# A change to a kernel

A Trainium2 kernel in Tile. Each change is traced through the code before it is run; then its result is given, and at the end why.

## The inputs

From the reference program:

~~~python
D_MODEL = 1024
BATCH = 1
SEQ = 1024
DEPTH = 1
DILATED_PATTERNS = ((128, 1), (512, 4), (2048, 16))
N_GROUPS = len(DILATED_PATTERNS)
HEADS_PER_GROUP = 4
N_HEADS_A = N_GROUPS * HEADS_PER_GROUP
HEAD_DIM = 128
QKV_WIDTH = N_HEADS_A * HEAD_DIM
ATTN_OUT = HEADS_PER_GROUP * HEAD_DIM
CONV_DIM = D_MODEL
CONV_WIDTH = 31
D_FF = 2816
FFN_CONV_WIDTH = 3
N_BUCKETS = 32
MAX_DISTANCE = 2048
IN_WIDTH = 3 * QKV_WIDTH + 2 * CONV_DIM + 2 * D_MODEL
RMS_EPS = 1e-6
LN_EPS = 1e-5
NEG_INF = -1e30
kernel_name = "hybrid_dilated_attn_conformer_convffn"
_drawn_inputs = setup_inputs
def setup_inputs(seed: int = 0) -> dict:
    key = jax.random.key(seed)
    ks = jax.random.split(key, 24)
    f32 = jnp.float32
    nrm = lambda k, shape, scale: jax.random.normal(k, shape, f32) * scale
    gain = lambda k, shape: 1.0 + 0.05 * jax.random.normal(k, shape, f32)
    return {
        "x": jax.random.normal(ks[0], (BATCH, SEQ, D_MODEL), f32),
        "w_in": nrm(ks[1], (DEPTH, D_MODEL, IN_WIDTH), D_MODEL ** -0.5),
        "b_gate": nrm(ks[2], (DEPTH, 2 * D_MODEL), 0.02),
        "rel_bias": nrm(ks[3], (N_BUCKETS, N_HEADS_A), 0.5),
        "w_attn_out": nrm(ks[4], (DEPTH, ATTN_OUT, D_MODEL), ATTN_OUT ** -0.5),
        "conv_dw_w": nrm(ks[5], (DEPTH, CONV_WIDTH, CONV_DIM), CONV_WIDTH ** -0.5),
        "conv_dw_b": nrm(ks[6], (DEPTH, CONV_DIM), 0.02),
        "conv_ln_g": gain(ks[7], (DEPTH, CONV_DIM)),
        "conv_ln_b": nrm(ks[8], (DEPTH, CONV_DIM), 0.02),
        "conv_pw_w": nrm(ks[9], (DEPTH, CONV_DIM, D_MODEL), CONV_DIM ** -0.5),
        "w_out": nrm(ks[10], (DEPTH, D_MODEL, D_MODEL), D_MODEL ** -0.5),
        "norm_mix_pre": gain(ks[11], (DEPTH, D_MODEL)),
        "norm_mix_post": gain(ks[12], (DEPTH, D_MODEL)),
        "norm_ffn_pre": gain(ks[13], (DEPTH, D_MODEL)),
        "norm_ffn_post": gain(ks[14], (DEPTH, D_MODEL)),
        "w_up": nrm(ks[15], (DEPTH, D_MODEL, 2 * D_FF), D_MODEL ** -0.5),
        "ffn_conv_w": nrm(ks[16], (DEPTH, FFN_CONV_WIDTH, 2 * D_FF), FFN_CONV_WIDTH ** -0.5),
        "ffn_conv_b": nrm(ks[17], (DEPTH, 2 * D_FF), 0.02),
        "w_down": nrm(ks[18], (DEPTH, D_FF, D_MODEL), D_FF ** -0.5),
    }
def setup_inputs(seed=0):
    import zlib
    import numpy as np
    out = dict(_drawn_inputs(seed))
    spreads = {}
    factors = {'b_gate': 8.0, 'conv_ln_b': 3.492, 'ffn_conv_b': 3.476}
    for name, (base, spread) in spreads.items():
        noise = np.random.default_rng([zlib.crc32(name.encode()), seed]).standard_normal(out[name].shape)
        drawn = base * np.exp(spread * noise) if base else spread * noise
        out[name] = __import__('jax').numpy.asarray(drawn.astype(out[name].dtype))
    for name, factor in factors.items():
        out[name] = (out[name] * factor).astype(out[name].dtype)
    return out
~~~

## The kernel

This version passes the check below. Parts that the changes do not touch are left out, as marked.

~~~python
import math
from contextlib import ExitStack
import numpy as np
import concourse.bass as bass
import concourse.tile as tile
from concourse import mybir
from concourse.masks import make_identity
from concourse._compat import with_exitstack
F32 = mybir.dt.float32
F32R = mybir.dt.float32r
I32 = mybir.dt.int32
AF = mybir.ActivationFunctionType
ALU = mybir.AluOpType
AX = mybir.AxisListType
P = 128
S = 1024
D = 1024
KC = D // P
NT = S // P
NH = 4
HD = 128
DFF = 2816
NF = DFF // P
TAPS = 31
RMS_EPS = 1e-6
# ... lines 26 to 32 left out
BCOLS = 1024
# ... lines 34 to 39 left out
    sel = np.zeros((33, BCOLS), np.float32)
    sel[32] = MASK
# ... lines 42 to 57 left out
        first = n == 0 if g == 0 else n % 2 == 0 if g == 1 else True
# ... lines 59 to 64 left out
def trunk_kernel(ctx: ExitStack, tc: tile.TileContext, a, out):
    nc = tc.nc
    PSUM = bass.MemoryType.PSUM
    const = ctx.enter_context(tc.tile_pool(name="const", bufs=1))
    wpool = ctx.enter_context(tc.tile_pool(name="wpool", bufs=1))
    dpool = ctx.enter_context(tc.tile_pool(name="dpool", bufs=32))
    psum = ctx.enter_context(tc.tile_pool(name="psum", bufs=1, space=PSUM))
    dram = ctx.enter_context(tc.tile_pool(name="dram", bufs=1, space=bass.MemoryType.DRAM))
    def pp_tile():
        return psum.tile([P, S], F32, tag="pp", name="pp", bufs=2)
    banks = [0]
    def ps_tile(shape=(P, 512), tag=None):
        if tag is None:
            tag = ("ps", "pt", "ps", "po")[banks[0] % 4]
            banks[0] += 1
        return psum.tile(list(shape), F32, tag=tag, name=tag, bufs=2 if tag == "ps" else 1)
    n_tiles = [0]
    def dt(dtype=F32, shape=(P, S)):
        n_tiles[0] += 1
        return dpool.tile(list(shape), dtype, tag="d", name=f"d{n_tiles[0]}", uniquify=True)
    def f(ap):
        return ap.bitcast(F32)
    ident = const.tile([P, P], F32, name="ident")
    make_identity(nc, ident)
    mix_g = const.tile([P, KC], F32, name="mix_g")
    ffn_g = const.tile([P, KC], F32, name="ffn_g")
    conv_w = const.tile([P, KC, TAPS], F32, name="conv_w")
    conv_b = const.tile([P, KC], F32, name="conv_b")
    gate_b = const.tile([P, 2 * KC], F32, name="gate_b")
# ... lines 94 to 105 stand in the diff
        t = pool.tile([P, n], F32, tag=f"{tag}t", name=f"{tag}t", bufs=2)
        nc.vector.tensor_scalar(h, ss, scale, eps, op0=ALU.mult, op1=ALU.add)
        nc.vector.tensor_scalar(t.bitcast(I32), h.bitcast(I32), 1, None, op0=ALU.logical_shift_right)
        nc.vector.tensor_scalar(y.bitcast(I32), t.bitcast(I32), -1.0, float(0x5F3759DF - (1 << 31)),
                                op0=ALU.mult, op1=ALU.add)
        nc.vector.tensor_scalar(h, h, 0.5, None, op0=ALU.mult)
        for _ in range(3):
            if n == 1:
                nc.vector.scalar_tensor_tensor(t, y, h, y, op0=ALU.mult, op1=ALU.mult)
            else:
                nc.vector.tensor_mul(t, y, y)
                nc.vector.tensor_mul(t, t, h)
            nc.vector.scalar_tensor_tensor(y, t, 1.5, y, op0=ALU.subtract, op1=ALU.mult)
        return y
    def transposed(rows, parts, gain, tag=None):
        n = len(rows)
        for k in range(KC):
            pt = ps_tile((P, n, P), tag)
            for t in range(n):
                nc.tensor.transpose(pt[:, t, :], rows[t][:, k * P:(k + 1) * P], ident)
            pt = pt.rearrange("p a b -> p (a b)")
            hi, lo = parts(k)
            nc.scalar.activation(hi, pt, AF.Copy, scale=gain[:, k:k + 1])
            nc.vector.scalar_tensor_tensor(lo, pt, gain[:, k:k + 1], f(hi), op0=ALU.mult, op1=ALU.subtract)
    def split(raw, shape, pool, tag, bufs):
        hi = pool.tile(list(shape), F32R, tag=f"{tag}h", name=f"{tag}h", bufs=bufs)
        lo = pool.tile(list(shape), F32R, tag=f"{tag}l", name=f"{tag}l", bufs=bufs)
        nc.scalar.copy(hi, raw)
        nc.vector.tensor_sub(lo, raw, f(hi))
        return hi, lo
    def load_pair(src, groups):
        res = []
        for g in range(groups):
            raw = wpool.tile([P, 2, 256], F32, tag="wr", name="wr", bufs=3)
            nc.sync.dma_start(raw, src[g])
            res.append(split(raw, (P, 2, 256), wpool, "w", 7))
        return res
    def load_v(g, k):
        raw = wpool.tile([P, NH * HD], F32, tag="wr", name="wr", bufs=3)
        nc.sync.dma_start(raw, a["w_v"][g, k])
        return split(raw, (P, NH * HD), wpool, "w", 7)
    def mm3(ps, lh, ll, rh, rl, first, last):
        nc.tensor.matmul(ps, lh, rh, start=first, stop=False)
        nc.tensor.matmul(ps, lh, rl, start=False, stop=False)
        nc.tensor.matmul(ps, ll, rh, start=False, stop=last)
    def project(w, c, x, ps, halves=(0, 1)):
        nk = 2 * len(w)
        cs = slice(c * P, c * P + P)
        for h in halves:
            for k in range(nk):
# ... lines 156 to 243 stand in the diff
                r = 4 if g == 1 else 8
                return ap.rearrange("p (i r) -> p r i", r=r)
            def blocks(ap, g):
                if g == 0:
                    return ap
                r = 4 if g == 1 else 8
                return ap.rearrange("p (r i) -> p r i", r=r)
            def values_of(g):
                vt = [dt(F32R, (P, NH, 2, HD)) for _ in range(NT)]
                st = 1 if g == 0 else 4 if g == 1 else 8
# ... lines 254 to 260 stand in the diff
                            ps = pv[t4 // 2][:, (t4 % 2) * 512:(t4 % 2) * 512 + 512]
                            sl = slice(o, o + (P - 1) * st + 1, st)
                            nc.tensor.matmul(ps, hTh[k][:, sl], wh, start=k == 0, stop=False)
                            nc.tensor.matmul(ps, hTh[k][:, sl], wl, start=False, stop=False)
                            nc.tensor.matmul(ps, hTl[k][:, sl], wh, start=False, stop=k == KC - 1)
                    for t4 in range(4):
                        src = pv[t4 // 2][:, (t4 % 2) * 512:(t4 % 2) * 512 + 512].rearrange("p (j c) -> p j c", c=HD)
                        dst = vt[half * 4 + t4]
                        nc.scalar.copy(dst[:, :, 0, :], src)
                        nc.vector.tensor_sub(dst[:, :, 1, :], src, f(dst[:, :, 0, :]))
                return vt
            def head(g, j, vt, n_out):
                bt = att.tile([P, 256], F32, tag="bias", name="bias", bufs=2)
# ... lines 274 to 280 left out
                qh, ql, kh, kl = (dt(F32R) for _ in range(4))
# ... lines 282 to 291 left out
            def core(g, j, bt, qk, vt):
# ... lines 293 to 298 left out
                    ps = ps_tile((P, 2, 256), "ps")
# ... lines 300 to 319 left out
                    pt = ps_tile((P, 4, P), "pt")
# ... lines 321 to 326 left out
                    po = ps_tile((P, 2, 2 * HD), "po")
# ... lines 328 to 339 left out
                def spill():
                    for scr, src in ((oscr, ost), (mscr, ml)):
# ... lines 342 to 344 left out
                        elif g == 1:
                            dst = scr.rearrange("(n q r) g j e -> q r n g j e", n=2, r=4)
                            for r in range(4):
                                nc.gpsimd.dma_start(dst[:, r, :, g, j, :], src[:, 2 * r:2 * r + 2, :])
                        else:
                            dst = scr.rearrange("(q b) g j e -> q b g j e", b=8)[:, :, g, j, :]
                            nc.gpsimd.dma_start(dst, src)
                ps = [scores(st) for st in steps[:2]]
                pe = softmax(steps[0], ps[0])
                for i, st in enumerate(steps):
                    if i + 2 < len(steps):
                        ps.append(scores(steps[i + 2]))
# ... lines 357 to 382 stand in the diff
            nc.scalar.dma_start(ln_g, a["ln_g"])
            nc.scalar.dma_start(ln_b, a["ln_b"])
            def nat_tile():
                return mid.tile([P, S], F32, tag="nat", name="nat", bufs=5)
            mls = mid.tile([P, NT, 3, NH, 2], F32, name="mls")
            beta = mid.tile([P, NT, 3, NH], F32, name="beta")
            wsum = mid.tile([P, NT, NH], F32, name="wsum")
# ... lines 390 to 405 left out
            def merge(n):
                if not aTh:
                    aTh.extend(dt(F32R) for _ in range(NH))
                    aTl.extend(dt(F32R) for _ in range(NH))
                ld = mid.tile([P, 3, NH, HD], F32, tag="ld", name="ld", bufs=2)
                nc.sync.dma_start(ld, oscr[n * P:(n + 1) * P])
                for g in range(3):
                    nc.vector.tensor_mul(ld[:, g], ld[:, g], beta[:, n, g].unsqueeze(2).to_broadcast((P, NH, HD)))
                nc.vector.tensor_add(ld[:, 0], ld[:, 0], ld[:, 1])
                nc.vector.tensor_add(ld[:, 0], ld[:, 0], ld[:, 2])
                pt = ps_tile((P, 4, P))
                for j in range(NH):
                    nc.tensor.transpose(pt[:, j, :], ld[:, 0, j, :], ident)
                cs = slice(n * P, (n + 1) * P)
                for j in range(NH):
# ... lines 421 to 431 stand in the diff
                for t in range(4 * h, 4 * h + 4):
                    x = nat_tile()
                    nc.sync.dma_start(x, convn[t * P:(t + 1) * P, :])
                    st = mid.tile([P, 2, 6], F32, tag="st", name="st", bufs=2)
# ... lines 436 to 439 left out
                    r = rsqrt_of(mv[:, 1:2], 1.0, LN_EPS, mid, "ln")
                    nc.vector.tensor_scalar(x, x, mv[:, 0:1], r, op0=ALU.subtract, op1=ALU.mult)
                    nat.append(x)
                for k in range(KC):
                    pt = ps_tile((P, 4, P))
# ... lines 445 to 447 left out
                    nc.scalar.activation(s, pt.rearrange("p a b -> p (a b)"), AF.Silu,
                                         scale=ln_g[:, k:k + 1], bias=ln_b[:, k:k + 1])
# ... lines 450 to 481 left out
        h2T, X = {}, {}
        tok = ctx.enter_context(tc.tile_pool(name="tok", bufs=1))
        def u_tile():
            return tok.tile([P, S], F32, tag="u", name="u", bufs=6)
        with tc.tile_pool(name="res", bufs=1) as res:
# ... lines 487 to 491 left out
                    raw = wpool.tile([P, 512], F32, tag="wr", name="wr", bufs=3)
# ... lines 493 to 502 left out
            for h in range(2):
                h2 = []
                for t in range(4):
# ... lines 506 to 515 left out
                    ss = res.tile([P, 4], F32, tag="ss", name="ss", bufs=2)
                    cols = [slice(q * 512, q * 512 + 512) for q in range(2)]
                    if T < NT - 1:
# ... lines 519 to 521 left out
                        po = oc
# ... lines 523 to 526 left out
                    for q, cs in enumerate(cols):
                        nc.vector.scalar_tensor_tensor(y[:, cs], po[:, cs], r, post[:, cs], op0=ALU.mult, op1=ALU.mult)
                        nc.vector.tensor_add(xr[:, cs], y[:, cs], xr[:, cs])
                        nc.scalar.activation(y[:, cs], xr[:, cs], AF.Square, accum_out=ss[:, 2 + q:3 + q])
                    nc.gpsimd.dma_start(x2s[T * P:(T + 1) * P, :], xr)
                    nc.vector.tensor_add(ss[:, 2:3], ss[:, 2:3], ss[:, 3:4])
                    r2 = rsqrt_of(ss[:, 2:3], 1.0 / D, RMS_EPS, res, "rp")
                    nc.vector.tensor_scalar(y, xr, r2, None, op0=ALU.mult)
                    h2.append(y)
                if h == 0:
                    for k in range(KC):
                        h2T[k] = dt(F32R, (P, 2, 512))
                    transposed(h2, lambda k: (h2T[k][:, 0], h2T[k][:, 1]), ffn_g)
        def parts(x):
# ... lines 541 to 550 stand in the diff
                c = k + 4 * n
                for t in range(4):
                    nc.tensor.transpose(pt[:, t, :], h2[t][:, c * P:c * P + P], ident)
                x = wide[k][:, n * 512:(n + 1) * 512]
                nc.scalar.activation(x, pt.rearrange("p a b -> p (a b)"), AF.Copy, scale=ffn_g[:, c:c + 1])
                X[("B12", "B22")[n], k] = parts(x)
        b12 = [w[:, 0:512] for w in wide]
        b22 = [w[:, 512:1024] for w in wide]
        ts = [u_tile() for _ in range(2)]
        ts = [ts[k // 2][:, (k % 2) * 512:(k % 2) * 512 + 512] for k in range(4)]
        for k in range(4):
            nc.vector.tensor_sub(ts[k], b12[k], f(h2T[k][:, 0]))
# ... lines 563 to 574 left out
    with tc.tile_pool(name="ffn", bufs=1) as ffn:
        fscr = dram.tile([NF, P, S], F32, name="fscr")
        uscr = dram.tile([2, 2, P, S], F32, name="uscr")
        def scaled(src, c):
            o = u_tile()
            nc.scalar.activation(o, src, AF.Identity, scale=ffn_w[:, c, 2:3], bias=ffn_b[:, c:c + 1])
            return o
        def taps(o, src, c):
            for k in (1, 0):
                d = 2 - k
                nc.vector.scalar_tensor_tensor(o[:, d:], src[:, :S - d], ffn_w[:, c, k:k + 1], o[:, d:],
                                               op0=ALU.mult, op1=ALU.add)
        def raw_tile(early=False):
            if early:
# ... lines 589 to 606 stand in the diff
            for h in range(2):
                for n, j in enumerate(js):
                    if n == 0:
                        both = pp_tile()
                        pss = [both[:, 0:512], both[:, 512:1024]]
                    else:
                        pss = [ps_tile(tag=tag) for tag in (("ps", "ps"), ("pt", "po"))[h]]
                    for c, ps in enumerate(pss):
                        for kh in range(2):
                            key = j, 2 * c + kh
                            if h == 0 or key not in kept:
                                w = wsplit(quadrant(*key))
                                if len(kept) < 7:
# ... lines 620 to 626 stand in the diff
                for c in range(2):
                    nc.gpsimd.dma_start(uscr[j, c], us[j, c])
        def plain_out(j):
            o = []
            for c in range(2):
                u = u_tile()
                nc.gpsimd.dma_start(u, uscr[j, c])
                o.append(scaled(u, c * NF + j))
                taps(o[c], u, c * NF + j)
# ... lines 636 to 678 stand in the diff
                self.ov = scaled(self.val, NF + self.j)
            def taps_gate(self):
                taps(self.og, self.gate, self.j)
            def gelu(self):
                nc.scalar.activation(self.og, self.og, AF.Gelu_apprx_tanh)
            def taps_val(self):
                taps(self.ov, self.val, NF + self.j)
            def join(self):
# ... lines 687 to 709 stand in the diff
        def finish(T, banks):
            xr = u_tile()
            nc.sync.dma_start(xr, x2s[T * P:(T + 1) * P, :])
            o = u_tile()
            nc.scalar.copy(o[:, cols[0]], banks[0])
            nc.vector.tensor_copy(o[:, cols[1]], banks[1])
            ss = ffn.tile([P, 2], F32, tag="ss", name="ss", bufs=2)
            for q, cs in enumerate(cols):
                sq = ffn.tile([P, 512], F32, tag="ws", name="sq", bufs=4)
                nc.scalar.activation(sq, o[:, cs], AF.Square, accum_out=ss[:, q:q + 1])
                nc.vector.tensor_mul(o[:, cs], o[:, cs], post[:, cs])
# ... lines 721 to 725 left out
        def down(h, late=3):
            wide = [pp_tile() for _ in range(2)]
            banks = [[w[:, cs] for cs in cols] for w in wide]
            banks += [[ps_tile(tag="ps") for _ in range(2)], [ps_tile(tag=tag) for tag in ("pt", "po")]]
            def load(k):
                ft = dt(F32R, (P, 2, 512))
                nc.gpsimd.dma_start(f(ft[:, 1]), fscr[k][:, h * 512:(h + 1) * 512])
                nc.scalar.copy(ft[:, 0], f(ft[:, 1]))
                nc.vector.tensor_sub(ft[:, 1], f(ft[:, 1]), f(ft[:, 0]))
                w = []
                for cs in cols:
                    raw = raw_tile()
                    nc.sync.dma_start(raw, a["w_down"][k * P:(k + 1) * P, cs])
                    w.append(wsplit(raw))
                return ft, w
# ... lines 741 to 758 left out
def _pairs(w, cols):
    K, N = w.shape
    blk = w.reshape(K // 256, 2, P, N // P, P)
    out = []
    for c0, c1 in cols:
        out.append(np.stack([blk[:, :, :, c0], blk[:, :, :, c1]], axis=3).transpose(0, 2, 1, 3, 4))
    return np.ascontiguousarray(np.stack(out).reshape(len(cols), K // 256, P, 2, 256))
def _quads(w, cols):
    blk = w.reshape(2, 4, P, w.shape[1] // P, P)
    out = [blk[:, :, :, c].transpose(0, 2, 1, 3).reshape(2, P, 512) for pair in cols for c in pair]
    return np.ascontiguousarray(np.stack(out).reshape(len(cols), 4, P, 512))
_OUT = ((1, S, D), "float32")
def _layout(i):
    w_in = i["w_in"][0]
    b = {"v": 24, "c_val": 36, "c_gate": 44, "g_a": 52, "g_c": 60}
    def vec(v):
        return np.ascontiguousarray(v.reshape(-1, P).T)
    two = [(2 * m, 2 * m + 1) for m in range(4)]
    return {
        "x": i["x"][0],
# ... lines 779 to 788 stand in the diff
        "w_up": _quads(i["w_up"][0], [(j, NF + j) for j in range(NF)]),
        "w_down": i["w_down"][0],
        "gate_b": vec(i["b_gate"][0]),
        "conv_w": np.ascontiguousarray(i["conv_dw_w"][0].reshape(TAPS, KC, P).transpose(2, 1, 0)),
        "conv_b": vec(i["conv_dw_b"][0]), "ln_g": vec(i["conv_ln_g"][0]), "ln_b": vec(i["conv_ln_b"][0]),
        "ffn_w": np.ascontiguousarray(i["ffn_conv_w"][0].reshape(3, 2 * NF, P).transpose(2, 1, 0)),
        "ffn_b": vec(i["ffn_conv_b"][0]),
    }
def kernel(**inputs):
    import concourse.bacc as bacc
    from concourse.bass_utils import run_bass_kernel_spmd
# ... lines 800 to 810 left out
~~~

## The check

Each version is built for the chip and then run in the instruction-level simulator with its race detector on. The run must end, and the outputs must be finite and agree with the reference within bounds. A version can fail by a data race, a semaphore race, a deadlock, NaN or inf, wrong values, a read of memory that it has not written, or a refusal by the build. The simulator fills memory that was never written with NaN and refuses most reads of bytes that still belong to an earlier tile. Tile gives a tile its slot at its first write; tiles of one tag take their slots in the order in which the code first writes them, while other ready work may be reordered; a deadlock over slots is found when the kernel is built. The race detector takes semaphore waits and drains, with what follows from them, as order. Queue order serves between TensorE's matmuls and transposes, except in the row-tile case below; on another engine it does not order a compute instruction's write after an earlier compute instruction's read, whatever the distance. It also counts as data races, when nothing orders them, two engines on one PSUM bank and 32-partition quadrant, reads included; two matmuls from different row tiles of one tiling mode into one bank and quadrant; and two Pool instructions in which different Q7 cores both read or both write the same 16 partitions, the cores being counted from each operand's start partition. A wait on an engine's compute instruction covers its earlier compute instructions. Most reads of SBUF or PSUM bytes last written under another tensor's name are refused, padding included.

## Change 1, to the kernel above

~~~diff
--- before.py
+++ after.py
@@ -94,12 +94,12 @@
     ffn_w = const.tile([P, 2 * NF, 3], F32, name="ffn_w")
     ffn_b = const.tile([P, 2 * NF], F32, name="ffn_b")
     def small_loads():
-        nc.scalar.dma_start(ffn_g, a["ffn_g"])
-        nc.scalar.dma_start(conv_w, a["conv_w"])
-        nc.scalar.dma_start(conv_b, a["conv_b"])
-        nc.scalar.dma_start(gate_b, a["gate_b"])
-        nc.scalar.dma_start(ffn_w, a["ffn_w"])
-        nc.scalar.dma_start(ffn_b, a["ffn_b"])
+        nc.gpsimd.dma_start(ffn_g, a["ffn_g"])
+        nc.gpsimd.dma_start(conv_w, a["conv_w"])
+        nc.gpsimd.dma_start(conv_b, a["conv_b"])
+        nc.gpsimd.dma_start(gate_b, a["gate_b"])
+        nc.gpsimd.dma_start(ffn_w, a["ffn_w"])
+        nc.gpsimd.dma_start(ffn_b, a["ffn_b"])
     def rsqrt_of(ss, scale, eps, pool, tag, n=1):
         h = pool.tile([P, n], F32, tag=f"{tag}h", name=f"{tag}h", bufs=2)
         y = pool.tile([P, n], F32, tag=f"{tag}y", name=f"{tag}y", bufs=2)
@@ -156,88 +156,266 @@
                 wh, wl = w[k // 2]
                 xh, xl = x(k, h)
                 mm3(ps[:, h * 512:h * 512 + 512], wh[:, k % 2, cs], wl[:, k % 2, cs], xh, xl, k == 0, k == nk - 1)
+    def wsplit(raw):
+        return split(raw, (P, 512), wpool, "w", 7)
+    WEIGHT = {"P1": "a11", "P2": "a12", "P3": "s4", "P4": "a22", "P5": "s1", "P6": "s2", "P7": "s3"}
+    OPERAND = {"P1": "B11", "P2": "B21", "P3": "B22", "P4": "T4", "P5": "T1", "P6": "T2", "P7": "T3"}
+    AT = {"P1": 2, "P5": 4, "P2": 7, "P6": 8, "P7": 10, "P3": 12, "P4": 13}
+    RAWS = ("a11", "a12", "a21", "a22")
+    AHEAD = 5
+    LO, HI = slice(0, 512), slice(512, 1024)
+    def product(ps, w, X, x, first, last, open_=False):
+        for k in range(4):
+            cs = slice(k * P, k * P + P)
+            xh, xl = X[x, k]
+            for n, (wp, xp) in enumerate(((w[0], xh), (w[0], xl), (w[1], xh))):
+                nc.tensor.matmul(ps, wp[:, cs], xp, start=first and k == 0 and n == 0,
+                                 stop=last and k == 3 and n == 2, skip_group_check=open_)
+    class Seven:
+        raws = {}
+        def __init__(self, src, X, j):
+            self.src, self.X, self.j = src, X, j
+            self.t = {}
+        def load(self, name, q):
+            self.t[name] = self.raws[name]()
+            nc.sync.dma_start(self.t[name], self.src[q])
+        def sum_(self, name, op, a, b):
+            self.t[name] = self.sum_tile()
+            getattr(nc.gpsimd, op)(self.t[name], self.t[a], self.t[b])
+        def split(self, p):
+            self.t[p] = wsplit(self.t[WEIGHT[p]])
+        def multiply(self, p):
+            if p == "P1":
+                self.b1, self.b2 = [ps_tile(tag=tag) for tag in (("ps", "ps"), ("pt", "po"))[self.n % 2]]
+            b = self.b1 if p in ("P1", "P2", "P3") else self.b2
+            product(b, self.t[p], self.X, OPERAND[p], p in ("P1", "P5"), False, True)
+        def take(self, p):
+            if p == "P5":
+                self.gate = self.out_tile()
+                nc.scalar.copy(self.gate[:, HI], self.b2)
+                nc.scalar.copy(self.b2, self.b1)
+            elif p == "P2":
+                nc.scalar.copy(self.gate[:, LO], self.b1)
+            elif p == "P6":
+                nc.scalar.copy(self.b1, self.b2)
+            elif p == "P7":
+                self.val = self.out_tile()
+                nc.vector.tensor_add(self.val[:, HI], self.b2, self.gate[:, HI])
+            elif p == "P3":
+                nc.vector.tensor_add(self.gate[:, HI], self.b1, self.gate[:, HI])
+            elif p == "P4":
+                nc.scalar.copy(self.val[:, LO], self.b2)
+        def steps(self):
+            yield from ((AT[p], 0, lambda p=p: self.multiply(p)) for p in AT)
+            yield from ((AT[p] - AHEAD, 2, lambda p=p: self.split(p)) for p in AT)
+            yield from ((AT[p], 5, lambda p=p: self.take(p)) for p in AT)
+            for at, name, q in ((-5, "a21", 2), (-5, "a22", 3), (-5, "a11", 0), (0, "a12", 1), (5, "a22", 3)):
+                yield at, 1, lambda name=name, q=q: self.load(name, q)
+            for at, *args in ((-3, "s1", "tensor_add", "a21", "a22"), (-2, "s3", "tensor_sub", "a11", "a21"),
+                              (-1, "s2", "tensor_sub", "s1", "a11"), (3, "s4", "tensor_sub", "a12", "s2")):
+                yield at, 3, lambda args=args: self.sum_(*args)
+            for at, what in self.after():
+                yield at, 4, what
+    def weave(pairs, sum_tile, extra=()):
+        todo = list((at, rank, -1, what) for at, rank, what in extra)
+        for n, pair in enumerate(pairs):
+            pair.n, pair.sum_tile = n, sum_tile
+            todo += [(7 * n + at, rank, n, what) for at, rank, what in pair.steps()]
+        with tc.manual_schedule():
+            for *_, what in sorted(todo, key=lambda x: x[:3]):
+                what()
     with ExitStack() as mix:
         hTh, hTl = [], []
         def full(xh, xl):
             return lambda k, h: (xh[k][:, h * 512:h * 512 + 512], xl[k][:, h * 512:h * 512 + 512])
         h_in = full(hTh, hTl)
-        with tc.tile_pool(name="xs", bufs=1) as xs:
-            xt = [dt() for _ in range(NT)]
-            for i in range(NT):
-                nc.sync.dma_start(xt[i], a["x"][i * P:(i + 1) * P, :])
-            nc.scalar.dma_start(mix_g, a["mix_g"])
-            hTh += [dt(F32R) for _ in range(KC)]
-            hTl += [dt(F32R) for _ in range(KC)]
-            first_w = None
-            for T0, n in ((0, 1), (1, 3), (4, 4)):
-                rows = xt[T0:T0 + n]
-                ss = xs.tile([P, 4], F32, tag="ss", name="ss", bufs=2)
-                for t in range(n):
-                    sq = xs.tile([P, D], F32, tag="sq", name="sq", bufs=2)
-                    nc.scalar.activation(sq, rows[t], AF.Square, accum_out=ss[:, t:t + 1])
-                r = rsqrt_of(ss[:, :n], 1.0 / D, RMS_EPS, xs, f"rx{n}", n)
-                for t in range(n):
-                    if n == 4 and t == 3:
-                        nc.scalar.mul(rows[t], rows[t], r[:, t:t + 1])
-                    else:
-                        nc.vector.tensor_scalar(rows[t], rows[t], r[:, t:t + 1], None, op0=ALU.mult)
-                ts = slice(T0 * P, (T0 + n) * P)
-                transposed(rows, lambda k: (hTh[k][:, ts], hTl[k][:, ts]), mix_g)
-                if not first_w:
-                    first_w = [load_v(0, k) for k in range(4)]
-            small_loads()
         convn = dram.tile([S, D], F32, name="convn")
         oscr = dram.tile([S, 3, NH, HD], F32, name="oscr")
         mscr = dram.tile([S, 3, NH, 2], F32, name="mscr")
         sigc = dram.tile([KC, P, S], F32, name="sigc")
         vscr = dram.tile([12, BCOLS], F32, name="vscr")
         bscr = dram.tile([12, P, BW[0]], F32, name="bscr")
+        cinscr = dram.tile([KC, P, S], F32, name="cinscr")
+        def conv_taps(m, cin, acc):
+            yield lambda: nc.vector.tensor_scalar(acc, cin[:, 0:S], conv_w[:, m, 0:1], conv_b[:, m:m + 1],
+                                                  op0=ALU.mult, op1=ALU.add)
+            for k in range(1, TAPS):
+                yield lambda k=k: nc.vector.scalar_tensor_tensor(acc, cin[:, k:k + S], conv_w[:, m, k:k + 1], acc,
+                                                                 op0=ALU.mult, op1=ALU.add)
+        def conv_half(nat, acc, q, tag=None):
+            pt = ps_tile((P, 4, P), "pt") if tag is None else pp_tile()[:, 0:512].rearrange("p (a b) -> p a b", b=P)
+            for k in range(4):
+                nc.tensor.transpose(pt[:, k, :], acc[:, (4 * q + k) * P:(4 * q + k + 1) * P], ident)
+            nc.scalar.copy(nat[:, q * 512:(q + 1) * 512], pt.rearrange("p a b -> p (a b)"))
+        def conv_store(m, nat):
+            nc.gpsimd.dma_start(
+                convn.rearrange("(n p) (m c) -> p n m c", p=P, c=P)[:, :, m, :],
+                nat[:, 0:S].rearrange("p (n c) -> p n c", c=P))
+        with tc.tile_pool(name="pre", bufs=1) as pre:
+            def raw_tile():
+                return pre.tile([P, 512], F32, tag="wq", name="wq", bufs=2)
+            def early_tile():
+                return wpool.tile([P, 512], F32, tag="wr", name="wr", bufs=3)
+            def u_tile():
+                return pre.tile([P, S], F32, tag="u", name="u", bufs=4)
+            def cin_tile():
+                return pre.tile([P, TAPS - 1 + S], F32, tag="cin", name="cin", bufs=2)
+            xt = [dt() for _ in range(NT)]
+            for i in range(4):
+                nc.sync.dma_start(xt[i], a["x"][i * P:(i + 1) * P, :])
+            nc.scalar.dma_start(mix_g, a["mix_g"])
+            small_loads()
+            hTh += [dt(F32R) for _ in range(KC)]
+            hTl += [dt(F32R) for _ in range(KC)]
+            def norm_rows(T0, n):
+                rows = xt[T0:T0 + n]
+                ss = pre.tile([P, 4], F32, tag="ss", name="ss", bufs=2)
+                for t in range(n):
+                    sq = dt()
+                    nc.scalar.activation(sq, rows[t], AF.Square, accum_out=ss[:, t:t + 1])
+                r = rsqrt_of(ss[:, :n], 1.0 / D, RMS_EPS, pre, f"rx{n}", n)
+                for t in range(n):
+                    if n == 4 and t >= 2:
+                        nc.scalar.mul(rows[t], rows[t], r[:, t:t + 1])
+                    else:
+                        nc.vector.tensor_scalar(rows[t], rows[t], r[:, t:t + 1], None, op0=ALU.mult)
+                return rows
+            for T0, n in ((0, 1), (1, 3)):
+                ts = slice(T0 * P, (T0 + n) * P)
+                transposed(norm_rows(T0, n), lambda k: (hTh[k][:, ts], hTl[k][:, ts]), mix_g)
+            X = {}
+            for k in range(KC):
+                for b, h in (("B11", LO), ("B12", HI)) if k < 4 else (("B21", LO), ("B22", HI)):
+                    X[b, k % 4] = (hTh[k][:, h], hTl[k][:, h])
+            cins = [cin_tile() for _ in range(2)]
+            kept = {}
+            def glu_plain(h):
+                for j in range(2):
+                    if j == 0:
+                        both = pp_tile()
+                        pss = [both[:, LO], both[:, HI]]
+                    else:
+                        pss = [ps_tile(tag=tag) for tag in (("ps", "ps"), ("pt", "po"))[h]]
+                    for c, ps in enumerate(pss):
+                        for kh in range(2):
+                            key = j, 2 * c + kh
+                            if h == 0 or key not in kept:
+                                raw = early_tile()
+                                nc.sync.dma_start(raw, a["w_glu"][key])
+                                w = wsplit(raw)
+                                if len(kept) < 7:
+                                    kept[key] = w
+                            else:
+                                w = kept[key]
+                            product(ps, w, X, ("B11", "B21", "B12", "B22")[2 * h + kh], kh == 0, kh == 1)
+                    cs = slice(TAPS - 1 + h * 512, TAPS - 1 + (h + 1) * 512)
+                    nc.scalar.activation(cins[j][:, cs], pss[0], AF.Sigmoid)
+                    nc.vector.tensor_mul(cins[j][:, cs], pss[1], cins[j][:, cs])
+            for cin in cins:
+                nc.gpsimd.memset(cin[:, 0:TAPS - 1], 0.0)
+            glu_plain(0)
+            for i in range(4, 8):
+                nc.sync.dma_start(xt[i], a["x"][i * P:(i + 1) * P, :])
+            rows = norm_rows(4, 4)
+            def parts(x, hi, lo):
+                nc.scalar.copy(hi, x)
+                nc.vector.tensor_sub(lo, x, f(hi))
+            wide = [u_tile() for _ in range(4)]
+            for k in range(4):
+                for n in range(2):
+                    pt = ps_tile((P, 4, P))
+                    c = k + 4 * n
+                    for t in range(4):
+                        nc.tensor.transpose(pt[:, t, :], rows[t][:, c * P:c * P + P], ident)
+                    x = wide[k][:, n * 512:(n + 1) * 512]
+                    nc.scalar.activation(x, pt.rearrange("p a b -> p (a b)"), AF.Copy, scale=mix_g[:, c:c + 1])
+                    parts(x, hTh[c][:, HI], hTl[c][:, HI])
+            def operand(name, k, x):
+                t = dt(F32R, (P, 2, 512))
+                parts(x, t[:, 0], t[:, 1])
+                X[name, k] = (t[:, 0], t[:, 1])
+            b12 = [w[:, LO] for w in wide]
+            b22 = [w[:, HI] for w in wide]
+            sums = [dt() for _ in range(2)]
+            sums = [sums[k // 2][:, (LO, HI)[k % 2]] for k in range(4)]
+            for k in range(4):
+                nc.vector.tensor_sub(sums[k], b12[k], f(X["B11", k][0]))
+                nc.vector.tensor_sub(sums[k], sums[k], f(X["B11", k][1]))
+                operand("T1", k, sums[k])
+            for k in range(4):
+                nc.vector.tensor_sub(sums[k], b22[k], sums[k])
+                operand("T2", k, sums[k])
+            for k in range(4):
+                nc.gpsimd.tensor_sub(b12[k], b22[k], b12[k])
+                operand("T3", k, b12[k])
+            for k in range(4):
+                nc.vector.tensor_sub(sums[k], f(X["B21", k][0]), sums[k])
+                nc.vector.tensor_add(sums[k], sums[k], f(X["B21", k][1]))
+                operand("T4", k, sums[k])
+            glu_plain(1)
+            class Mix(Seven):
+                raws = {"a11": raw_tile, "a12": raw_tile, "a21": early_tile, "a22": early_tile}
+                out_tile = staticmethod(u_tile)
+            class Glu(Mix):
+                def after(self):
+                    g = lambda: self.gate
+                    return ((13, lambda: nc.scalar.activation(g(), g(), AF.Sigmoid)),
+                            (14, lambda: nc.vector.tensor_mul(g(), g(), self.val)),
+                            (15, lambda: nc.gpsimd.dma_start(cinscr[self.j], g())))
+            class Gates(Mix):
+                def open_(self, x, m):
+                    nc.scalar.activation(x, x, AF.Sigmoid, bias=gate_b[:, KC + m:KC + m + 1])
+                def after(self):
+                    m = 2 * self.j
+                    return ((13, lambda: self.open_(self.gate, m)),
+                            (14, lambda: nc.gpsimd.dma_start(sigc[m], self.gate)),
+                            (14, lambda: self.open_(self.val, m + 1)),
+                            (15, lambda: nc.gpsimd.dma_start(sigc[m + 1], self.val)))
+            extra = []
+            acc = [None]
+            def conv_start():
+                acc[0] = pre.tile([P, S], F32, tag="acc", name="acc", bufs=1)
+            for m, at in ((0, 3), (1, 40)):
+                cin = cins[m]
+                extra.append((at, 0, conv_start))
+                for i in range(TAPS):
+                    extra.append((at + i, 4.5, lambda m=m, cin=cin, i=i: list(conv_taps(m, cin, acc[0]))[i]()))
+                for q in range(2):
+                    extra.append((at + TAPS + 1 + q, -1, lambda cin=cin, q=q: conv_half(cin, acc[0], q, "pp")))
+                extra.append((at + TAPS + 4, 4.5, lambda m=m, cin=cin: conv_store(m, cin)))
+            weave([Glu(a["w_glu"][m], X, m) for m in range(2, KC)] + [Gates(a["w_gc"][m], X, m) for m in range(4)],
+                  lambda: pre.tile([P, 512], F32, tag="ws", name="ws", bufs=4), extra)
         with tc.tile_pool(name="att", bufs=1) as att:
             relb = att.tile([33, 12], F32, name="relb")
             sel = att.tile([33, BCOLS], F32, tag="cin", name="sel", bufs=2)
             vrow = att.tile([12, BCOLS], F32, tag="cin", name="vrow", bufs=2)
             nc.vector.memset(relb[32:33, :], 1.0)
-            nc.scalar.dma_start(relb[0:32, :], a["rel_bias"])
-            nc.scalar.dma_start(sel, a["sel"])
+            nc.gpsimd.dma_start(relb[0:32, :], a["rel_bias"])
+            nc.gpsimd.dma_start(sel, a["sel"])
             for h in range(2):
                 pv = ps_tile()
                 nc.tensor.matmul(pv[:12, :], relb, sel[:, h * 512:(h + 1) * 512], start=True, stop=True)
                 nc.vector.tensor_copy(vrow[:, h * 512:(h + 1) * 512], pv[:12, :])
-            nc.scalar.dma_start(vscr, vrow)
+            nc.gpsimd.dma_start(vscr, vrow)
             for g in range(3):
-                nc.scalar.dma_start(
+                nc.gpsimd.dma_start(
                     bscr[4 * g:4 * g + 4, :, :BW[g]],
                     vscr[4 * g:4 * g + 4, BOFF[g]:BOFF[g] + BW[g]].unsqueeze(1).to_broadcast((4, P, BW[g])))
             ready = []
-            def conv(m, cin):
+            def conv(m):
+                cin = att.tile([P, TAPS - 1 + S], F32, tag="cin", name="cin", bufs=2)
                 acc = att.tile([P, S], F32, tag="acc", name="acc", bufs=2)
+                nc.gpsimd.memset(cin[:, 0:TAPS - 1], 0.0)
+                nc.gpsimd.dma_start(cin[:, TAPS - 1:], cinscr[m])
                 with tc.high_priority(offset=-LAG):
-                    nc.vector.tensor_scalar(acc, cin[:, 0:S], conv_w[:, m, 0:1], conv_b[:, m:m + 1],
-                                            op0=ALU.mult, op1=ALU.add)
-                    for k in range(1, TAPS):
-                        nc.vector.scalar_tensor_tensor(acc, cin[:, k:k + S], conv_w[:, m, k:k + 1], acc,
-                                                       op0=ALU.mult, op1=ALU.add)
+                    for tap in conv_taps(m, cin, acc):
+                        tap()
                 ready.append((m, cin, acc))
             def conv_out():
                 m, nat, acc = ready.pop(0)
                 for q in range(2):
-                    pt = ps_tile((P, 4, P), "pt")
-                    for k in range(4):
-                        nc.tensor.transpose(pt[:, k, :], acc[:, (4 * q + k) * P:(4 * q + k + 1) * P], ident)
-                    nc.scalar.copy(nat[:, q * 512:(q + 1) * 512], pt.rearrange("p a b -> p (a b)"))
-                nc.gpsimd.dma_start(
-                    convn.rearrange("(n p) (m c) -> p n m c", p=P, c=P)[:, :, m, :],
-                    nat[:, 0:S].rearrange("p (n c) -> p n c", c=P))
-            def glu(m):
-                w = load_pair(a["w_glu"][m], 4)
-                pv, pg = pp_tile(), pp_tile()
-                cin = att.tile([P, TAPS - 1 + S], F32, tag="cin", name="cin", bufs=2)
-                project(w, 1, h_in, pg)
-                nc.scalar.activation(cin[:, TAPS - 1:], pg, AF.Sigmoid)
-                project(w, 0, h_in, pv)
-                nc.vector.memset(cin[:, 0:TAPS - 1], 0.0)
-                nc.vector.tensor_mul(cin[:, TAPS - 1:], pv, cin[:, TAPS - 1:])
-                conv(m, cin)
+                    conv_half(nat, acc, q)
+                conv_store(m, nat)
             def perm(ap, g):
                 if g == 0:
                     return ap
@@ -254,7 +432,7 @@
                 for half in range(2):
                     pv = [pp_tile() for _ in range(2)]
                     for k in range(KC):
-                        wh, wl = first_w[k] if (g, half) == (0, 0) and k < 4 else load_v(g, k)
+                        wh, wl = load_v(g, k)
                         for t4 in range(4):
                             T = half * 4 + t4
                             o = T * P if g == 0 else (T % 2) * 512 + T // 2 if g == 1 else T
@@ -357,26 +535,26 @@
                     nxt = softmax(steps[i + 1], ps[i + 1]) if i + 1 < len(steps) else None
                     values(st, pe)
                     pe = nxt
-            glus = {(0, 0): [0], (0, 1): [1], (0, 3): [2], (1, 1): [3], (1, 3): [4], (2, 1): [5], (2, 3): [6, 7]}
+            convs = {(0, 0): [2], (0, 2): [3], (1, 0): [4], (1, 2): [5], (2, 0): [6], (2, 2): [7]}
             for g in range(3):
                 vt = values_of(g)
                 for j in range(NH):
-                    head(g, j, vt, 0 if j % 2 == 0 else len(ready) if (g, j) == (2, 3) else min(len(ready), 1))
-                    for m in glus.get((g, j), ()):
-                        glu(m)
-            def gates(mp, which, sink):
-                w = load_pair(a["w_gate"][which * 4 + mp], 4)
+                    head(g, j, vt, j % 2 if (g, j) != (2, 3) else 0)
+                    for m in convs.get((g, j), ()):
+                        conv(m)
+            ga = {}
+            def gates(mp):
+                w = load_pair(a["w_gate"][mp], 4)
                 for c in range(2):
                     m = 2 * mp + c
                     pg = pp_tile()
                     project(w, c, h_in, pg)
-                    sg = dt()
-                    nc.scalar.activation(sg, pg, AF.Sigmoid, bias=gate_b[:, which * KC + m:which * KC + m + 1])
-                    sink(m, sg)
-            for mp in range(4):
-                gates(mp, 1, lambda m, sg: nc.sync.dma_start(sigc[m], sg))
-                if mp % 2:
-                    conv_out()
+                    ga[m] = dt()
+                    nc.scalar.activation(ga[m], pg, AF.Sigmoid, bias=gate_b[:, m:m + 1])
+            for mp in range(2):
+                gates(mp)
+            while ready:
+                conv_out()
         with tc.tile_pool(name="mid", bufs=1) as mid:
             ln_g = mid.tile([P, KC], F32, name="ln_g")
             ln_b = mid.tile([P, KC], F32, name="ln_b")
@@ -421,11 +599,10 @@
                     nc.scalar.copy(aTh[j][:, cs], pt[:, j, :])
                     nc.vector.tensor_sub(aTl[j][:, cs], pt[:, j, :], f(aTh[j][:, cs]))
             weights()
-            ga = {}
-            for mp in range(4):
-                gates(mp, 0, ga.__setitem__)
-                merge(2 * mp)
-                merge(2 * mp + 1)
+            for n in range(NT):
+                if n % 4 == 0:
+                    gates(2 + n // 4)
+                merge(n)
             cT = {}
             def norm_half(h):
                 nat = []
@@ -541,10 +718,11 @@
             t = dt(F32R, (P, 2, 512))
             nc.scalar.copy(t[:, 0], x)
             nc.vector.tensor_sub(t[:, 1], x, f(t[:, 0]))
-            return t
+            return t[:, 0], t[:, 1]
         wide = []
         for k in range(4):
-            X["B11", k], X["B21", k] = h2T[k], h2T[k + 4]
+            for n, b in enumerate(("B11", "B21")):
+                X[b, k] = (h2T[k + 4 * n][:, 0], h2T[k + 4 * n][:, 1])
             wide.append(dt())
             for n, tag in enumerate(("pt", "po")):
                 pt = ps_tile((P, 4, P), tag)
@@ -589,18 +767,9 @@
                 return wpool.tile([P, 512], F32, tag="wr", name="wr", bufs=3)
             return ffn.tile([P, 512], F32, tag="wq", name="wq", bufs=5)
         def quadrant(j, q):
-            raw = raw_tile(j < 2)
+            raw = raw_tile(True)
             nc.sync.dma_start(raw, a["w_up"][j, q])
             return raw
-        def wsplit(raw):
-            return split(raw, (P, 512), wpool, "w", 7)
-        def product(ps, w, x, first, last, open_=False):
-            for k in range(4):
-                cs = slice(k * P, k * P + P)
-                xh, xl = X[x, k][:, 0], X[x, k][:, 1]
-                for n, (wp, xp) in enumerate(((w[0], xh), (w[0], xl), (w[1], xh))):
-                    nc.tensor.matmul(ps, wp[:, cs], xp, start=first and k == 0 and n == 0,
-                                     stop=last and k == 3 and n == 2, skip_group_check=open_)
         def up_plain(js):
             us = {(j, c): u_tile() for j in js for c in range(2)}
             kept = {}
@@ -620,7 +789,7 @@
                                     kept[key] = w
                             else:
                                 w = kept[key]
-                            product(ps, w, ("B11", "B21", "B12", "B22")[2 * h + kh], kh == 0, kh == 1)
+                            product(ps, w, X, ("B11", "B21", "B12", "B22")[2 * h + kh], kh == 0, kh == 1)
                     for c, ps in enumerate(pss):
                         nc.scalar.copy(us[j, c][:, h * 512:(h + 1) * 512], ps)
             for j in js:
@@ -636,43 +805,11 @@
             nc.scalar.activation(o[0], o[0], AF.Gelu_apprx_tanh)
             nc.vector.tensor_mul(o[0], o[0], o[1])
             nc.gpsimd.dma_start(fscr[j], o[0])
-        WEIGHT = {"P1": "a11", "P2": "a12", "P3": "s4", "P4": "a22", "P5": "s1", "P6": "s2", "P7": "s3"}
-        OPERAND = {"P1": "B11", "P2": "B21", "P3": "B22", "P4": "T4", "P5": "T1", "P6": "T2", "P7": "T3"}
-        AT = {"P1": 2, "P5": 4, "P2": 7, "P6": 8, "P7": 10, "P3": 12, "P4": 13}
-        AHEAD = 5
-        class Seven:
+        class Up(Seven):
+            raws = {name: (lambda: ffn.tile([P, 512], F32, tag="wq", name="wq", bufs=5)) for name in RAWS}
+            out_tile = staticmethod(u_tile)
             def __init__(self, j):
-                self.j = j
-                self.t = {}
-            def load(self, name, q):
-                self.t[name] = quadrant(self.j, q)
-            def sum_(self, name, op, a, b):
-                self.t[name] = ffn.tile([P, 512], F32, tag="ws", name="ws", bufs=4)
-                getattr(nc.gpsimd, op)(self.t[name], self.t[a], self.t[b])
-            def split(self, p):
-                self.t[p] = wsplit(self.t[WEIGHT[p]])
-            def multiply(self, p):
-                if p == "P1":
-                    self.b1, self.b2 = [ps_tile(tag=tag) for tag in (("ps", "ps"), ("pt", "po"))[self.j % 2]]
-                b = self.b1 if p in ("P1", "P2", "P3") else self.b2
-                product(b, self.t[p], OPERAND[p], p in ("P1", "P5"), False, True)
-            def take(self, p):
-                lo, hi = slice(0, 512), slice(512, 1024)
-                if p == "P5":
-                    self.gate = u_tile()
-                    nc.scalar.copy(self.gate[:, hi], self.b2)
-                    nc.scalar.copy(self.b2, self.b1)
-                elif p == "P2":
-                    nc.scalar.copy(self.gate[:, lo], self.b1)
-                elif p == "P6":
-                    nc.scalar.copy(self.b1, self.b2)
-                elif p == "P7":
-                    self.val = u_tile()
-                    nc.vector.tensor_add(self.val[:, hi], self.b2, self.gate[:, hi])
-                elif p == "P3":
-                    nc.vector.tensor_add(self.gate[:, hi], self.b1, self.gate[:, hi])
-                elif p == "P4":
-                    nc.scalar.copy(self.val[:, lo], self.b2)
+                super().__init__(a["w_up"][j], X, j)
             def scale_gate(self):
                 self.og = scaled(self.gate, self.j)
             def scale_val(self):
@@ -687,23 +824,11 @@
                 nc.vector.tensor_mul(self.og, self.og, self.ov)
             def store(self):
                 nc.gpsimd.dma_start(fscr[self.j], self.og)
-            def steps(self):
-                yield from ((AT[p], 0, lambda p=p: self.multiply(p)) for p in AT)
-                yield from ((AT[p] - AHEAD, 2, lambda p=p: self.split(p)) for p in AT)
-                yield from ((AT[p], 5, lambda p=p: self.take(p)) for p in AT)
-                for at, name, q in ((-5, "a21", 2), (-5, "a22", 3), (-5, "a11", 0), (0, "a12", 1), (5, "a22", 3)):
-                    yield at, 1, lambda name=name, q=q: self.load(name, q)
-                for at, *args in ((-3, "s1", "tensor_add", "a21", "a22"), (-2, "s3", "tensor_sub", "a11", "a21"),
-                                  (-1, "s2", "tensor_sub", "s1", "a11"), (3, "s4", "tensor_sub", "a12", "s2")):
-                    yield at, 3, lambda args=args: self.sum_(*args)
-                for at, what in ((13, self.scale_gate), (14, self.taps_gate), (14, self.scale_val), (15, self.gelu),
-                                 (15, self.taps_val), (16, self.join), (17, self.store)):
-                    yield at, 4, what
+            def after(self):
+                return ((13, self.scale_gate), (14, self.taps_gate), (14, self.scale_val), (15, self.gelu),
+                        (15, self.taps_val), (16, self.join), (17, self.store))
         up_plain((0, 1))
-        todo = [(7 * n + at, rank, n, what) for n in range(NF - 2) for at, rank, what in Seven(n + 2).steps()]
-        with tc.manual_schedule():
-            for *_, what in sorted(todo, key=lambda x: x[:3]):
-                what()
+        weave([Up(n + 2) for n in range(NF - 2)], lambda: ffn.tile([P, 512], F32, tag="ws", name="ws", bufs=4))
         post = dt()
         nc.scalar.dma_start(post, a["norm_ffn_post"].to_broadcast((P, D)))
         cols = [slice(q * 512, q * 512 + 512) for q in range(2)]
@@ -779,10 +904,11 @@
         "mix_g": vec(i["norm_mix_pre"][0]), "norm_mix_post": i["norm_mix_post"],
         "ffn_g": vec(i["norm_ffn_pre"][0]), "norm_ffn_post": i["norm_ffn_post"],
         "rel_bias": i["rel_bias"], "sel": bias_selector(),
-        "w_glu": _pairs(w_in, [(b["c_val"] + m, b["c_gate"] + m) for m in range(KC)]),
+        "w_glu": _quads(w_in, [(b["c_gate"] + m, b["c_val"] + m) for m in range(KC)]),
+        "w_gc": _quads(w_in, [(b["g_c"] + m, b["g_c"] + m + 1) for m in range(0, KC, 2)]),
         "w_qk": _pairs(w_in, [(h, 12 + h) for h in range(12)]),
         "w_v": np.ascontiguousarray(w_in[:, b["v"] * P:(b["v"] + 12) * P].reshape(KC, P, 3, 512).transpose(2, 0, 1, 3)),
-        "w_gate": _pairs(w_in, [(b["g_a"] + m, b["g_a"] + m + 1) for m in range(0, 16, 2)]),
+        "w_gate": _pairs(w_in, [(b["g_a"] + m, b["g_a"] + m + 1) for m in range(0, KC, 2)]),
         "w_attn_out": _pairs(i["w_attn_out"][0], two),
         "conv_pw": _pairs(i["conv_pw_w"][0], two),
         "w_out": i["w_out"][0],
~~~

### Trace

1. Hunks in order.
   - `small_loads` moves six constant loads to the Pool queue.
   - `wsplit`, `product`, `Seven` and `weave` move up, and gain `X`, `raws`, `out_tile`, `after` and `extra`.
   - Pool `xs` becomes `pre` (tags `wq` 2, `u` 4, `cin` 2, `acc` 1, `ws` 4). The first-half norm, `glu_plain(0)`, the second-half norm, the sums T1 to T4, `glu_plain(1)` and a weave of 6 `Glu` and 4 `Gates` pairs follow. `cinscr` is new DRAM.
   - `att`: loads move to the Pool queue, `conv(m)` reloads `cin` from `cinscr`, and `first_w` goes.
   - Head loop: `convs` replaces `glus`; gates 0 and 1 run in `att`, gates 2 and 3 in `mid`.
   - FFN: `X` holds pairs of APs, the raws of `quadrant` are always early, and `Up` subclasses `Seven`.
   - Layout: `w_glu` becomes quads with gate first, `w_gc` is new, and `w_gate` is halved.

2. Moved small loads. They are plain copies with matching shapes and dtypes, and Pool may issue DMAs. Each tile is still written before its readers, and Tile makes the waits. Closed.

3. Space while `pre` is open, in bytes per partition.
   - `dpool`: 32 × 4096 = 131072.
   - `wpool`: 3 × 2048 + 14 × 2048 = 34816.
   - `const`, printed tiles: 512 + 32 + 32 + 992 + 32 + 64 + 528 + 192 = 2384.
   - `pre`: `wq` 4096, `u` 16384, `cin` 2 × 4224 = 8448, `acc` 4096, `ws` 8192, `ss` 64, and nine rsqrt tags × 2 × 32 = 576. That makes 41856.
   - The sum is 210128. The Trainium skill's SBUF page puts usable space near 208 KiB, which is 212992. It fits with about 2.8 KB to spare on the printed tiles.

4. `glu_plain(0)` and the `wh`/`wl` tags, bufs=7. Keys come as (0,0) to (0,3), then (1,0) to (1,3). The line `if len(kept) < 7: kept[key] = w` keeps the first seven, and each is read again in `glu_plain(1)`. Does the eighth split, (1,3), starve? It needs one kept tile released, which needs the h=1 product of key (0,0). That product reads `X["B12", k]`, the HI half of `hTh[k]`, which the intervening transposes write.

5. Those transposes use `ps_tile()`. The two earlier `transposed` calls advance `banks[0]` to 16, and the cycle is ps, pt, ps, po. `glu_plain(0)` with j=1 holds both "ps" slots. Its first bank, `pss[0]`, ends with key (1,1), and only `nc.scalar.activation(cins[j][:, cs], pss[0], AF.Sigmoid)` reads it. That work is ready and frees one "ps" slot without the eighth weight. Each transposed tile is copied out and lets that slot go again, so B12 and B22 get written. The h=1 j=0 products go into the second "pp" slot, and key (0,0) is released. No cycle arises here.

6. `dpool`, tag "d", bufs=32: first trips. `xt` asks for 8, `hTh` 8 and `hTl` 8, with the HI rows of `xt` written later. The `sq = dt()` tiles are transient. During the first-half norm the demand is at most 4 + 4 + 16 tiles, which fits. In the second-half norm `xt[4..7]`, up to four `sq` and 16 of hT make 24. After the transposes every `xt` is free and 16 slots stay with `hTh`/`hTl`, since `load_v` products, `h_in` and the weave read them later.

7. The same tag while the sums are built. `sums = [dt() for _ in range(2)]` takes 2 slots, giving 18. `wide` comes from `u_tile`, so it takes none. Each `operand(name, k, x)` does `t = dt(F32R, (P, 2, 512))`, one slot of 4096 bytes.
   - T1, k = 0 to 3: 22.
   - T2: 26.
   - T3: 30.
   - T4 k=0: 31. T4 k=1: 32. `sums[0]`'s tile, holding k=0 and 1, now has its last reader, `nc.vector.tensor_sub(lo, x, f(hi))`, so the count returns to 31.
   - T4 k=2: 32.
   - T4 k=3: a 33rd slot is asked for.

8. Can anything be released before T4 k=3? The candidates are taken in turn.
   - The second sums tile: `operand("T4", 3, sums[3])` first runs `nc.scalar.copy(hi, x)` with `x` the HI half of that tile. The copy is both a reader of it and the first write of the new tile. The release must follow the copy, and the copy needs a slot.
   - T1, T2, T3 and T4 k=0 to 2: `OPERAND` maps P5, P6, P7 and P4 to them in every pair, down to the tenth. Their releases come at the end of the weave.
   - Could the weave finish first by reordering? Every pair's P4 runs over `for k in range(4)` and reads `X["T4", 3]`, the very tile without a slot. So the last readers stand behind it.
   - `hTh`/`hTl`: P1, P2 and P3 of the tenth pair read the LO halves of B11 and B21 and the HI halves of B22. `hTh[0..3]` is read again by `values_of` and `project` in any case.
   The 32 holders are 16 hT, 12 of T1 to T3, 3 of T4 and one sums tile. Each release waits on the copy or on work behind it.

9. Might a slot be shared, or the sums tile lie elsewhere? `dt` uses the single tag "d" with `bufs=32`, and no hunk alters that line. The old FFN takes its analogous scratch from `u_tile` (`ts = [u_tile() for _ in range(2)]`), so its scratch was never charged to "d". In the new block the charge swaps: `wide` is in "u", all four of them, and the sums are in "d". 16 + 16 operands alone fill the pool exactly. The cycle holds on every order, since first writes of one tag follow the code's order.

10. Weave slots, had it been reached. Pair n loads a21 and a22 at 7n − 5 and the second a22 at 7n + 5, all in `wr`. Pair 1's loads at 2 find a21 and a22 of pair 0 released at −2 and −3; a22 of pair 0 again, at 5, finds a slot. `wq`: a11 at −5, a12 at 0, a11 of pair 1 at 2 after the read at −1, a12 of pair 1 at 7 after the read at 3. `ws` runs s1 at −3, s3 −2, s2 −1, s4 3; the next s1 at 4 finds the first free. All fit.

11. Algebra and layout. `w_glu` quads put the gate column first, so quadrant rows 0 and 1 are gate and 2 and 3 value; `Glu.after` applies Sigmoid to `self.gate` and multiplies by `self.val`. `glu_plain` uses `pss[0]` as gate, which agrees. `w_gc` pairs m and m + 1 match `sigc[m]` and `sigc[m + 1]`. `gate_b` offset KC matches g_c.

12. `cinscr[m]` is written for m = 2 to 7 by `Glu` and read by `conv` for 2 to 7. m = 0 and 1 go straight from `cins`. No unwritten read appears there.

13. Weighing. The places in steps 4, 5 and 10 close. The one fault is in steps 7 and 8: tag "d" needs 33 slots for the fourth T4 operand while holding 32 that depend on it. It does not depend on timing, and a cycle over slots is found when the kernel is built. The forecast is a deadlock at `operand("T4", k, sums[k])` with k = 3.

Verdict before the run: it deadlocks (chance of passing: 5 in 100).

### Result

The version deadlocked.

~~~text
DeadlockException: Deadlock detected!
Tile d50_576 (needed by I-577, InstTensorCopy from kernel.py::321) is waiting for a slot of tag 'd' of pool 'dpool' (bufs=32); all of that tag's slots are held by d10_111, d11_112, d12_113, d13_114, d14_115, d15_116, d16_117, d17_118, d18_119, d19_120, d20_121, d21_122, d22_123, d23_124, d24_125, d34_506, d35_509, d36_514, d37_519, d38_524, d39_528, d40_532, d41_536, d42_540, d43_544, d44_548, d45_552, d46_556, d47_561, d48_566, d49_571, d9_110.
Tile wr_1051 (needed by I-1052, InstDMACopy from kernel.py::181) is waiting for a slot of tag 'wr' (without tag= or offset=, a tile's tag is its name) of pool 'wpool' (bufs=3); all of that tag's slots are held by wr_900, wr_985, wr_987.
If the tiles on a line above must be live at the same time, raise bufs= for their tag or give some of them another tag.
  line 933, in kernel: with tile.TileContext(nc, schedule_with_timeline_sim=True) as tc:
~~~

## Trying a fix

Steps 7 and 8 found this fault: d50_576 is the T4 tile for k = 3, and d34_506 among the 32 holders is the second sums tile, read by I-577 itself. The wr_1051 line closes no cycle of its own by step 10's counts. The patch takes the sums out of tag "d".

~~~diff
--- before.py
+++ after.py
@@ -337,6 +337,5 @@
             b12 = [w[:, LO] for w in wide]
             b22 = [w[:, HI] for w in wide]
-            sums = [dt() for _ in range(2)]
-            sums = [sums[k // 2][:, (LO, HI)[k % 2]] for k in range(4)]
+            sums = [pre.tile([P, 512], F32, tag="ws", name="ws", bufs=4) for _ in range(4)]
             for k in range(4):
                 nc.vector.tensor_sub(sums[k], b12[k], f(X["B11", k][0]))
~~~

Tag "d" then peaks at 16 hT tiles plus 16 operands, exactly 32. The four sums fill the four existing "ws" slots and are released by the T4 operands, before the weave needs them, so no bytes are added. The wr_1051 wait should clear with the first. The main risk is a later fault in the weave or in attention that the deadlock hid. Chance of passing: 72 in 100.

The patched version passed the check.

The run confirms that moving the sums out of tag "d" removes the deadlock, and that neither the `wr` wait nor anything later was a second fault; the patched version was not run on a chip. The patch cures the fault for the check and keeps the whole change. It gives up some freedom: the weave's first four "ws" tiles must wait for the sums' last readers.

## Why change 1 failed

Tile releases a slot only after all of the tile's accessors. An instruction that reads a tile and is also the first write of another tile of the same full tag can therefore not wait for the slot of the tile that it reads. Before the change nothing built T1 to T4 while `hTh` and `hTl` were held; the FFN block, which does build such operands, keeps its sums `ts` in `u_tile`, though its `wide` tiles are in tag "d".

On a chip. The build stops while the instructions are being ordered, so no program exists and nothing reaches a chip.

The trace in hindsight. Steps 7 and 8 decided it.

Step 3 is false in "The sum is 210128": it pads `ffn_b` from 176 to 192 but leaves `ffn_w` at 528. Padded to 32 bytes `ffn_w` is 544, so `const` is 2400 and the sum 210144, still below 212992. In step 9, "its scratch was never charged to "d"" holds for `ts` alone: the FFN block's `wide.append(dt())` takes slots of "d".

The doubt that step 4 raises about the eighth split, and step 5 closes, and the slot fit of step 10 were both reached by the patched version, which passed with those lines unchanged. The sums now take the four "ws" slots first, which step 10 did not count; they are released before the weave's sums need them.

To carry over. When scratch tiles share a tag that long-lived operands nearly fill, count the slots at each operand's first write, up to the last, and check whether the instruction that makes that write also reads a scratch tile in the same tag.
